# A change to a kernel

A Trainium2 kernel in raw Bass. Each change is traced through the code before it is run; then its result is given, and at the end why.

## The inputs

From the reference program:

~~~python
D_MODEL = 1024
BATCH = 1
SEQ = 256
DEPTH = 2
MIX_WIDTH = 2 * D_MODEL
RET_WIDTH = MIX_WIDTH // 4
SSD_WIDTH = MIX_WIDTH // 2
FOX_WIDTH = MIX_WIDTH // 4
RET_HEAD_DIM = 128
RET_HEADS = RET_WIDTH // RET_HEAD_DIM
SSD_HEAD_DIM = 64
SSD_HEADS = SSD_WIDTH // SSD_HEAD_DIM
SSD_GROUPS = 2
SSD_STATE = 128
CONV_K = 4
CONV_DIM = SSD_WIDTH + 2 * SSD_GROUPS * SSD_STATE
FOX_HEAD_DIM = 64
FOX_HEADS = FOX_WIDTH // FOX_HEAD_DIM
CHUNK = 128
Q_BLOCK = 128
ROPE_BASE = 10000.0
EPS = 1e-6
IN_SIZES = (RET_WIDTH, RET_WIDTH, RET_WIDTH, RET_WIDTH,
            CONV_DIM, SSD_HEADS, SSD_WIDTH,
            FOX_WIDTH, FOX_WIDTH, FOX_WIDTH, FOX_WIDTH,
            FOX_HEADS)
N_IN = sum(IN_SIZES)
IN_OFFSETS = tuple(int(v) for v in np.cumsum(IN_SIZES)[:-1])
GRID_W = 64
CTX_LEN = 256
CONV_DIM_2 = 512
CONV_K_2 = 31
MLSTM_HEADS = 4
MLSTM_DIM = 1024
MLSTM_HEAD_DIM = MLSTM_DIM // MLSTM_HEADS
MLSTM_CHUNK = 64
M_INIT = -1e30
ATTN_HEADS = 8
ATTN_KV_HEADS = 2
def setup_inputs(seed=0):
    out = dict(first_inputs(seed))
    for name, value in second_inputs(seed + 1).items():
        if name != "x":
            out[name + "_2"] = value
    return out
def setup_inputs(seed=0):
    import zlib
    import numpy as np
    out = dict(_drawn_inputs(seed))
    spreads = {}
    factors = {'norm_g': 5.324,
     'conv_b': 6.723,
     'd_skip': 9.439,
     'ssd_norm_g': 8.0,
     'b_forget': 3.666,
     'norm1_w_2': 7.552,
     'norm2_w_2': 6.51,
     'branch_gate_b_2': 8.0,
     'conv_dw_b_2': 8.0,
     'conv_ln_w_2': 8.0,
     'conv_ln_b_2': 8.0,
     'mlstm_norm_w_2': 8.0,
     'q_norm_w_2': 8.0,
     'k_norm_w_2': 8.0,
     'ffn_conv_b_2': 7.051}
    for name, (base, spread) in spreads.items():
        noise = np.random.default_rng([zlib.crc32(name.encode()), seed]).standard_normal(out[name].shape)
        drawn = base * np.exp(spread * noise) if base else spread * noise
        out[name] = jnp.asarray(drawn.astype(out[name].dtype))
    for name, factor in factors.items():
        out[name] = (out[name] * factor).astype(out[name].dtype)
    return out
~~~

## The kernel

This version passes the check below. Parts that the changes do not touch are left out, as marked.

~~~python
from contextlib import ExitStack
import numpy as np
import concourse.bass as bass
from concourse import mybir
F32 = mybir.dt.float32
F32R = mybir.dt.float32r
I32 = mybir.dt.int32
ALU = mybir.AluOpType
ACT = mybir.ActivationFunctionType
AX_X = mybir.AxisListType.X
P = 128
D = 1024
KT = D // P
SEQ = 256
# ... lines 15 to 26 left out
CONV_K, CONV_T = 4, 12
# ... lines 28 to 34 left out
TT = CTX + SEQ
DW_K, DW_T = 31, 4
M_HEADS, M_DH = 4, 256
A_HEADS, A_KV, A_DH = 8, 2, 64
# ... lines 39 to 41 left out
SSD_GATES = (("z", 0), ("rg", 0), ("z", 1), ("rg", 1), ("z", 2), ("fg", 0), ("z", 3), ("fg", 1))
# ... lines 43 to 54 left out
def shape_constants():
# ... lines 56 to 63 left out
    for name, half in (("rota", 64), ("rotb", 32)):
# ... lines 65 to 92 left out
    low = (p[:, None] <= p[None, :])
# ... lines 94 to 144 left out
def conditioning_slots():
    slots = {(blk, l): [("ada", blk, l, s) for s in range(12 * blk)] for blk in (1, 2) for l in range(DEPTH)}
    first = slots[1, 0][4:8] + slots[1, 0][0:4]
# ... lines 148 to 161 left out
    late = slots[2, 1]
# ... lines 163 to 168 left out
def weight_slots(w):
# ... lines 170 to 173 left out
    first, hosts = conditioning_slots()
# ... lines 175 to 181 left out
    for name, parts in main:
# ... lines 183 to 185 left out
def main_slots(w):
# ... lines 187 to 194 left out
    def head_rows(l, s):
        half = w["w_attn_out_2"].shape[1] // A_KV
# ... lines 197 to 208 left out
        for half in range(2):
            for s in range(4):
                yield ("wo", 1, l, s, half), out_rows(l, s, half)
    for l in range(DEPTH):
# ... lines 213 to 226 left out
        for b, (name, nk) in enumerate((("w_conv_out_2", 4), ("w_attn_out_2", 4), ("w_mlstm_out_2", 8))):
            gate = (0, 2, 1)[b]
# ... lines 229 to 242 left out
SPLIT_BUFS = 4
# ... lines 244 to 264 left out
RING, RING_OPEN = 5, 3
# ... lines 266 to 268 left out
def ring_places(names):
    kept = {name: l for l in range(DEPTH) for name in kept_slots(l)}
    order, last = list(range(RING)), [None] * RING
    places, prior, ahead_of_kept = [], [], {}
# ... lines 273 to 280 left out
        last[r] = name
# ... lines 282 to 292 left out
    def step(self, *names):
        self.n += 1
        for name in names:
            self.found[name] = (self.key, self.n)
        return self.sems[self.key], 1
    def wait_ge(self, sem, value):
        if self.seen.get(id(sem), 0) < value:
            self.eng.wait_ge(sem, value)
            self.seen[id(sem)] = value
def program(nc, w, out, known):
# ... lines 303 to 305 left out
    with ctx:
# ... lines 307 to 326 left out
        w_high = sb("w_high", [P, SPLIT_BUFS, KT, P], F32R)
# ... lines 328 to 345 left out
        MIXED_AT, ROW_PARTS_AT = 15152, 23088
        V1_AT, RETP_AT = 4864, 25344
        CACC_AT, MQ_AT, MK_AT, AQ_AT, MO_AT, EM_AT = 2304, 4352, 8448, 16768, 18816, 24960
        MV_AT, PB_AT, FREE_AT = 12544, 20864, 19584
# ... lines 350 to 352 left out
        mixed_low = under([P, 16, SEQ], MIXED_AT)
# ... lines 354 to 357 left out
        h_high = {"one": one_high, "mix": under([P, KT, TT], MV_AT), "gate": under([P, KT, TT], PB_AT), "up": under([P, KT, TT], FREE_AT),
# ... lines 359 to 371 left out
        arena = sb("arena", [P, N_ARENA])
# ... lines 373 to 399 left out
        A = Carve()
# ... lines 401 to 410 left out
        xconv = A(CONV_T, SEQ)
        fv = A(2, 512)
        fgs = A(4, SEQ)
        A.at += -A.at % 16
        assert A.at == MIXED_AT
        mixed = A(16, SEQ)
# ... lines 417 to 444 left out
        def mixed_high(t):
            return ssd_highs[t // 4][:, t % 4, :] if t < KT else one_high[:, t - KT, :]
# ... lines 447 to 521 left out
        split_halves = [(name, j) for name, _ in slots if split_part(name) for j in range(1 if name[0] == "mg" else 2)]
        half_no = {half: n for n, half in enumerate(split_halves)}
# ... lines 524 to 531 left out
        def half_raw(n):
            (name, j), (nk, columns) = split_halves[n], half_size(n)
# ... lines 534 to 536 left out
        def half_high(n):
            nk, columns = half_size(n)
            if columns == 2 * P:
                return w_high[:, n % SPLIT_BUFS, :, :].rearrange("p a b -> p (a b)").rearrange("p (k n) -> p k n", n=columns)
            return w_high[:, n % SPLIT_BUFS, 0:nk, 0:columns]
        def half_low(n):
            (name, j), (nk, columns) = split_halves[n], half_size(n)
            place = ring_low[:, place_of[slot_of[name]], :].rearrange("p (k n) -> p k n", k=KT)
            if columns == 2 * P:
                return place[:, j * nk:(j + 1) * nk, :]
            return place[:, 0:nk, j * P:j * P + columns]
# ... lines 548 to 552 left out
        def when(name):
            if known is None:
                return sems["pe"], 0
            key, value = known[name]
            return sems[key], value
        @block.sync
        def _(sync):
# ... lines 560 to 566 left out
            def load_slot(n):
                name, parts = slots[n]
                if prior_of[n] is not None and prior_of[n][0] == "kept":
                    kept_l = prior_of[n][1]
                    sp.wait_ge(*when(("h_high", "gate", kept_l, KT - 1)))
                    sp.wait_ge(*when(("used", ("bg", kept_l, 0, GATES_WHOLE - 1))))
                elif prior_of[n] is not None:
                    sp.wait_ge(*when(("used", prior_of[n])))
                for nk, c0, nn, src, *place in parts:
                    k0, p0, p1 = (place + [0, 0, P][len(place):])[0:3]
                    load(f"ring{place_of[n]}", slot_view(name)[p0:p1, k0:k0 + nk, c0:c0 + nn], src, ("slot", name))
# ... lines 578 to 589 left out
            for n in range(first_main + 1, len(slots)):
                if slots[n][0] == ("wo", 1, DEPTH - 1, 3, 1):
# ... lines 592 to 608 left out
        def _(tensor):
# ... lines 610 to 613 left out
            def unit(name, banks=None):
# ... lines 615 to 617 left out
                if bank_owner[b] is not None:
# ... lines 619 to 622 left out
            def take(name):
                pe.wait_ge(*when(("slot", name)))
                return slot_view(name)
            def mm(o, a, b, first=True, last=True):
                return tensor.matmul(o, a, b, start=first, stop=last)
            def strip(o, wt, j, rhs, nk=KT, first=True, last=True, k0=0):
# ... lines 629 to 635 stand in the diff
                parts = parts or phase
# ... lines 637 to 651 stand in the diff
                    pe.wait_ge(*when(("h_low",) + parts + (k0 + k,)))
                    i = mm(o, half_high(n)[:, k, :], low[:, k0 + k, lo:end], False, last and k == nk - 1)
                return i
            pe.wait_ge(*when("cst"))
            def group_sum(u, x, n, t, of=KT):
# ... lines 657 to 679 left out
            def first_layer(l):
                u = unit(("ssq1", l))
                for t in range(KT):
                    pe.wait_ge(*when(("sq1", l, t)))
                    i = group_sum(u, (xconv if l else h1)[:, t, :], SEQ, t)
# ... lines 685 to 688 left out
                def project_half(part, s, j, banks=None):
# ... lines 690 to 694 left out
                    i = split_strip(u, name, j, 0, one_low, end=SEQ)
# ... lines 696 to 712 left out
                def project_values(s, tiles):
                    name = ("rv", l, s)
                    if tiles[0] == 0:
# ... lines 716 to 718 left out
                    for k in tiles:
# ... lines 720 to 722 left out
                    if tiles[-1] == KT - 1:
# ... lines 724 to 774 left out
                for b in range(2):
                    for half in range(2):
                        u = unit(("xst", l, b, half))
                        for t in range(4):
                            pe.wait_ge(*when(("xconv", l, half * 4 + t)))
                            i = tensor.transpose(u[:, t * P:(t + 1) * P], xconv[:, half * 4 + t, b * P:(b + 1) * P], ident)
                        i.then_inc(*pe.step(("full", ("xst", l, b, half))))
                for g in range(SSD_GROUPS):
                    u = unit(("cb", l, g))
                    pe.wait_ge(*when(("xconv", l, 8 + g)))
                    pe.wait_ge(*when(("xconv", l, 10 + g)))
                    mm(u[:, 0:SEQ], xconv[:, 8 + g, 0:P], xconv[:, 10 + g, :])
                    mm(u[:, SEQ:CAUSAL], xconv[:, 8 + g, P:SEQ], xconv[:, 10 + g, P:SEQ]).then_inc(*pe.step(("full", ("cb", l, g))))
# ... lines 788 to 809 left out
                def ssd_step(t):
                    project_half(*SSD_GATES[t], 0, GATE_BANKS)
                    for h in (2 * t + 3, 2 * t + 4):
                        if h < SSD_HEADS:
                            ssd_decay(h)
                        if h == 2 * t + 3:
                            if t == KT - 1:
                                fox_scores(0)
                            project_half(*SSD_GATES[t], 1, GATE_BANKS)
# ... lines 819 to 839 left out
                    tensor.transpose(u[:, SEQ:CAUSAL], s[:, SEQ:CAUSAL], ident).then_inc(*pe.step(("full", ("foxt", l, h))))
# ... lines 841 to 852 left out
                def stats():
                    u = unit(("stats", l), FOXO_BANKS)
                    w = SEQ // 4
                    for h in range(RET_HEADS):
                        pe.wait_ge(*when(("retsq", l, h // 2)))
                        group_sum(u[:, h * w:(h + 1) * w], k1[:, h, :], SEQ, 0, 1)
                    for t in range(KT):
                        pe.wait_ge(*when(("usq", l, t)))
                        i = group_sum(u[:, RET_HEADS * w:(RET_HEADS + 1) * w], xconv[:, t, :], SEQ, t)
                    i.then_inc(*pe.step(("full", ("stats", l))))
# ... lines 863 to 867 left out
                    i.then_inc(*pe.step(("full", name)))
                for t in range(KT):
                    ssd_step(t)
                def project_out(s, half, j):
                    name = ("wo", 1, l, s, half)
                    if j == 0:
# ... lines 874 to 880 stand in the diff
                    if h % 2 == 0 and 0 < h < FOX_HEADS - 2:
                        fox_scores(h + 2)
                    if h % 2 == 0 and h:
# ... lines 884 to 891 stand in the diff
                        spread(("retr", l, h - 5), 2 * (h - 5), 2)
                fox_values(FOX_HEADS - 2)
                for s in range(4):
                    for j in range(2):
                        if l == DEPTH - 1 and s == 3:
                            (context_spread if j else context_sums)()
# ... lines 898 to 908 left out
            def result_sums():
                u, ug = unit("ssqf", (5,)), unit("ssqg", (6,))
                for t in range(KT):
                    pe.wait_ge(*when(("sqf", t)))
                    i = group_sum(u, xconv[:, t, :], SEQ, t)
# ... lines 914 to 922 left out
            def second_layer(l):
# ... lines 924 to 937 left out
                def keys(e, tiles):
                    c = slice(e * CTX, e * CTX + SEQ)
                    for k in tiles:
# ... lines 941 to 944 left out
                def values(e, tiles):
                    for k in tiles:
# ... lines 947 to 967 left out
                def project_slot(part, s, lo, branch=()):
                    name = (part, l) + branch + (s,)
                    take(name)
                    for j in range(2):
                        strip_name = (part, l) + branch + (2 * s + j,)
                        u = unit(strip_name)
                        i = split_strip(u[:, lo:TT], name, j, lo)
# ... lines 975 to 978 left out
                def project_values(n, banks=tuple(range(8))):
# ... lines 980 to 987 left out
                    for k in range(KT):
                        pe.wait_ge(*when(("h_high", "back", l, k)))
                        pe.wait_ge(*when(("w_high", halves[k])))
# ... lines 991 to 994 left out
                    for k in range(KT):
                        pe.wait_ge(*when(("w_low", halves[k])))
# ... lines 997 to 1100 left out
                for n in range(len(jobs)):
                    todo = quarters(n, len(jobs))
                    first = 1 if n else len(todo)
# ... lines 1104 to 1297 left out
        def bank(name):
            return ps[:, units[name], :]
        def full(name):
            return ("full", name)
        def read(name):
            return ("read", name)
        @block.scalar
        def _(scalar):
# ... lines 1306 to 1310 left out
            scalar.activation(c_row[:, 0, :], c_row[:, 0, :], ACT.Silu).then_inc(*a.step(("silu", 0)))
            def high_parts(phase, n):
                while split_next[0] <= min(n, last_half[phase]):
                    m = split_next[0]
                    split_next[0] += 1
                    a.wait_ge(*when(("slot", split_halves[m][0])))
                    if m >= SPLIT_BUFS:
                        a.wait_ge(*when(("used_half", m - SPLIT_BUFS)))
                    scalar.activation(half_high(m), half_raw(m), ACT.Copy).then_inc(*a.step(("w_high", m)))
# ... lines 1320 to 1322 left out
            def first_layer(l):
# ... lines 1324 to 1330 left out
                for t in range(KT):
                    a.wait_ge(*when(("x1", l - 1, t) if l else "x_in"))
                    scalar.activation((xconv if l else h1)[:, t, :], xT[:, t, :], ACT.Square).then_inc(*a.step(("sq1", l, t)))
# ... lines 1334 to 1344 left out
                for s in range(2):
# ... lines 1346 to 1348 left out
                    scalar.activation(v1[:, :, s * 256:(s + 1) * 256], bank(("rv", l, s)).rearrange("p (a b) -> p a b", a=2), ACT.Copy).then_inc(*a.step(("v1", l, s), read(("rv", l, s))))
# ... lines 1350 to 1364 left out
                for s in range(2):
                    high_parts(one, half_no[("xbc", l, 0), s])
                    a.wait_ge(*when(full(("fv", l, s))))
                    scalar.activation(fv[:, :, s * 256:(s + 1) * 256], bank(("fv", l, s)).rearrange("p (a b) -> p a b", a=2), ACT.Copy).then_inc(*a.step(("fv", l, s), read(("fv", l, s))))
                def convolved(*tiles):
                    for t in tiles:
                        a.wait_ge(*when(("conv", l, t)))
                        scalar.activation(xconv[:, t, :], xconv[:, t, :], ACT.Silu, bias=col(g1, "conv_b")[:, t:t + 1]).then_inc(*a.step(("xconv", l, t)))
                a.wait_ge(*when("zeros"))
                for s in range(6):
                    high_parts(one, half_no[("xbc", l, s), 1] + 2)
# ... lines 1376 to 1380 left out
                    scalar.activation(xpad[:, 2 * s:2 * s + 2, CONV_K - 1:], bank(("xbc", l, s)).rearrange("p (a b) -> p a b", a=2), ACT.Copy).then_inc(*a.step(("xpad", l, s), read(("xbc", l, s))))
                    convolved(*CONVOLVED.get(("xbc", s), ()))
                for part, dst, scale in (("rq", q1, 1.0), ("rk", k1, RET_DH ** -0.5)):
                    for s in range(2):
                        high_parts(one, half_no[(part, l, s), 1] + 2)
                        a.wait_ge(*when(full((part, l, s))))
                        if l:
                            a.wait_ge(*when(("retn", l - 1, 1)))
                            a.wait_ge(*when(("full", ("stats", l - 1))))
                        scalar.activation(dst[:, 2 * s:2 * s + 2, :].rearrange("p a b -> p (a b)"), bank((part, l, s)), ACT.Copy, scale=scale).then_inc(*a.step(("raw" + part[1], l, s), read((part, l, s))))
                        convolved(*CONVOLVED.get((part, s), ()))
                for s in range(2):
                    high_parts(one, half_no[("fq", l, s), 1] + 2)
                    a.wait_ge(*when(full(("fq", l, s))))
                    scalar.activation(fqT[:, 2 * s:2 * s + 2, :], bank(("fq", l, s)).rearrange("p (a b) -> p a b", a=2), ACT.Copy, scale=FOX_DH ** -0.5).then_inc(*a.step(("fq", l, s), read(("fq", l, s))))
                convolved(*CONVOLVED["fq", 1])
                if l == 0:
                    a.wait_ge(*when("c_rows"))
                    scalar.activation(c_row[:, 1:3, :], c_row[:, 1:3, :], ACT.Silu).then_inc(*a.step(("silu", 1), ("silu", 2)))
                for s in range(2):
                    high_parts(one, half_no[("fk", l, s), 1] + 2)
                    a.wait_ge(*when(full(("fk", l, s))))
                    scalar.activation(fkT[:, 2 * s:2 * s + 2, :], bank(("fk", l, s)).rearrange("p (a b) -> p a b", a=2), ACT.Copy).then_inc(*a.step(("fk", l, s), read(("fk", l, s))))
                for b in range(2):
                    for half in range(2):
                        a.wait_ge(*when(full(("xst", l, b, half))))
                        a.wait_ge(*when(("roped", l, "k", 1)))
                        scalar.activation(xs_tok[:, b, half * 512:(half + 1) * 512], bank(("xst", l, b, half)), ACT.Copy).then_inc(*a.step(("xst", l, b, half), read(("xst", l, b, half))))
                for i2 in range(2):
                    a.wait_ge(*when(("reto", l, i2)))
                    scalar.activation(k1[:, 2 * i2:2 * i2 + 2, :], q1[:, 2 * i2:2 * i2 + 2, :], ACT.Square).then_inc(*a.step(("retsq", l, i2)))
                def gate_highs(part, s):
                    high_parts(one, half_no[(part, l, s), 1] + 2)
                def gate(part, s):
                    dst = {"z": zs, "rg": rgs, "fg": fgs}[part]
                    a.wait_ge(*when(full((part, l, s))))
                    scalar.activation(dst[:, 2 * s:2 * s + 2, :].rearrange("p a b -> p (a b)"), bank((part, l, s)), ACT.Silu).then_inc(*a.step((part, l, s), read((part, l, s))))
                def ssd_exp(h):
                    a.wait_ge(*when(("ssdd", l, h)))
# ... lines 1420 to 1428 stand in the diff
                    ssd_exp(2 * t + 2)
                    ssd_exp(2 * t + 3)
                    gate_highs(*SSD_GATES[t])
                    if t % 2 == 0:
                        for n in range(max(t - 1, 0), t + 1):
                            gate(*SSD_GATES[n])
                    if t > 1:
                        u_done(t - 2)
                def fox_exps(h):
                    hb = h % 2
                    a.wait_ge(*when(("foxm", l, h)))
                    s = fox_s[:, hb, :]
# ... lines 1441 to 1453 stand in the diff
                        scalar.activation(mixed_high(t), mixed[:, t, :], ACT.Copy).then_inc(*a.step(("h_high", "wo1", l, t)))
                for h in range(FOX_HEADS):
                    if h + 1 < FOX_HEADS:
                        fox_exps(h + 1)
                    a.wait_ge(*when(full(("foxt", l, h))))
                    if h >= 2:
                        a.wait_ge(*when(("foxv", l, h - 2)))
                    scalar.activation(fox_pT[:, h % 2, :], bank(("foxt", l, h))[:, 0:CAUSAL], ACT.Copy).then_inc(*a.step(("foxpT", l, h), read(("foxt", l, h))))
                    high_parts(mixing, half_no[("wo", 1, l, 0, 0), 0] + h + 2)
                    if h == 3:
                        a.wait_ge(*when(full(("ssdr", l))))
                        scalar.activation(rms1, bank(("ssdr", l))[:, 0:SEQ], ACT.Copy).then_inc(*a.step(("ssdr", l), read(("ssdr", l))))
                    if h == 1:
                        a.wait_ge(*when(full(("stats", l))))
                        u = bank(("stats", l))
                        ret, ssd = rstd[:, 0:RET_HEADS, :].rearrange("p a b -> p (a b)"), rstd[:, RET_HEADS, :]
                        scalar.activation(ret, u[:, 0:SEQ], ACT.Sqrt, scale=1.0 / RET_DH, bias=eps).then_inc(*a.step())
                        scalar.activation(ssd, u[:, SEQ:SEQ + SEQ // 4], ACT.Sqrt, scale=1.0 / D, bias=eps).then_inc(*a.step(("rstd_root", l), read(("stats", l))))
                    if h == 4:
# ... lines 1473 to 1478 stand in the diff
                        mixed_highs(15)
                high_parts(mixing, last_half[mixing])
            for l in range(DEPTH):
                first_layer(l)
            def modulate(l, i2, e, tiles):
                c0, st = ((0, 1), (CTX, 0))[e]
                a.wait_ge(*when(("gain2", l, i2)))
                for t in tiles:
# ... lines 1487 to 1489 left out
            def result_squares(tiles):
                for t in tiles:
                    a.wait_ge(*when(("x1", DEPTH - 1, t)))
                    scalar.activation(xconv[:, t, :], xT[:, t, :], ACT.Square).then_inc(*a.step(("sqf", t)))
                    scalar.activation(x_gained[:, t, :], xT[:, t, :], ACT.Square, scale=col("p0", "final_g")[:, t:t + 1]).then_inc(*a.step(("sqg", t)))
# ... lines 1495 to 1497 left out
            for t in range(KT):
                scalar.activation(ctx_sq[:, t, :], xcT[:, t, 0:CTX], ACT.Square).then_inc(*a.step(("sqc", t)))
# ... lines 1500 to 1509 left out
            def second_layer(l):
# ... lines 1511 to 1513 left out
                def square(i2, t, c0, c1, added, name):
                    a.wait_ge(*when(added))
                    scalar.activation(normed(l, i2)[:, t, c0:c1], xcT[:, t, c0:c1], ACT.Square).then_inc(*a.step(name))
# ... lines 1517 to 1535 left out
                def norm(i2, lo, streams):
                    if not lo:
# ... lines 1538 to 1541 left out
                        high_parts(*((("mix", l), half_no[("cug", l, 0), 1]) if i2 == 0 else (("up", l), half_no[("upg", l, 0), 1])))
# ... lines 1543 to 1553 left out
                    high_parts(*((("mix", l), half_no[("cug", l, 0), 1]) if i2 == 0 else (("up", l), half_no[("upg", l, 0), 1])))
                norm(0, 0, [(CTX, 0), (0, 1)])
                a.wait_ge(*when(full(("ak", l))))
                scalar.activation(ak, bank(("ak", l)), ACT.Copy).then_inc(*a.step(("akraw", l), read(("ak", l))))
                a.wait_ge(*when(full(("av", l))))
                scalar.activation(av.rearrange("p a b -> p (a b)"), bank(("av", l)), ACT.Copy).then_inc(*a.step(("av", l), read(("av", l))))
                mix = ("mix", l)
                for s in range(2):
                    for j in range(2):
                        t = 2 * s + j
                        high_parts(mix, half_no[("cug", l, s), j] + 2)
# ... lines 1565 to 1570 left out
                high_parts(mix, half_no[("mg", l), 0] + 2)
                a.wait_ge(*when(full(("mgraw", l))))
                scalar.activation(g_raw, bank(("mgraw", l))[0:16, :], ACT.Copy).then_inc(*a.step(("g_raw", l), read(("mgraw", l))))
                def keys(t):
                    high_parts(mix, half_no[("mk", l, t // 2), t % 2] + 2)
                    a.wait_ge(*when(full(("mk", l, t))))
                    scalar.activation(mk[:, t, :], bank(("mk", l, t)), ACT.Copy, scale=M_DH ** -0.5).then_inc(*a.step(("mk", l, t), read(("mk", l, t))))
# ... lines 1578 to 1593 left out
                for t in range(4):
                    high_parts(mix, half_no[("aq", l, t // 2), t % 2] + 2)
                    a.wait_ge(*when(full(("aq", l, t))))
                    scalar.activation(aq[:, t, lo:TT], bank(("aq", l, t))[:, lo:TT], ACT.Copy).then_inc(*a.step(("aqraw", l, t), read(("aq", l, t))))
                a.wait_ge(*when(("aqraw", l, 3)))
                a.wait_ge(*when(("glu", l, DW_T - 1)))
                scalar.activation(qk_sq(0), ak, ACT.Square).then_inc(*a.step(("aksq", l)))
                for t in range(4):
                    scalar.activation(qk_sq(t + 1)[:, lo:TT], aq[:, t, lo:TT], ACT.Square).then_inc(*a.step(("aqsq", l, t)))
                for t in range(KT):
                    high_parts(("back", l), half_no[("mq", l, t // 2), t % 2] + 2)
                    a.wait_ge(*when(full(("mq", l, t))))
                    scalar.activation(mq[:, t, lo:TT], bank(("mq", l, t))[:, lo:TT], ACT.Copy).then_inc(*a.step(("mq", l, t), read(("mq", l, t))))
# ... lines 1607 to 1611 left out
                    if t >= 4:
                        for name in ahead_of_kept[l]:
                            a.wait_ge(*when(("used", name)))
                        for k in range(2 * t - 8, 2 * t - 6):
                            a.wait_ge(*when(("h_high", "mix", l, k)))
                            scalar.activation(h_keep[:, k, :], h_high["mix"][:, k, :].bitcast(F32), ACT.Copy).then_inc(*a.step(("h_high", "back", l, k)))
                high_parts(("back", l), half_no[("mv", l, 1), 0])
                def values(quarter):
                    s, b2, b = quarter // 4, quarter // 2 % 2, quarter % 2
                    if b:
                        a.wait_ge(*when(full(("mv", l, s, b2))))
                        scalar.activation(mv[:, 2 * b2:2 * b2 + 2, s, 0:M_DH], bank(("mv", l, s, b2)).rearrange("p (a b) -> p a b", a=2), ACT.Copy).then_inc(*a.step(("mv", l, s, b2), read(("mv", l, s, b2))))
# ... lines 1624 to 1639 left out
                def turned(n):
                    h, c0, nk = jobs[n]
                    for b in range(2):
# ... lines 1643 to 1645 left out
                        scalar.activation(att_pT[:, n % 4, 0:nk // P, b * P:(b + 1) * P], bank(("attt", l, n, b))[:, 0:nk].rearrange("p (a b) -> p a b", b=P), ACT.Copy).then_inc(*a.step(("attpT", l, n, b), read(("attt", l, n, b))))
                exps(0)
                for n in range(len(jobs)):
# ... lines 1649 to 1651 left out
                    first = 1 if n else len(todo)
# ... lines 1653 to 1659 left out
                def squares(hd):
# ... lines 1661 to 1663 left out
                    for t in range(lo // P, 4):
                        x = (em, rr[:, 1, :])[t // 2][:, t % 2 * M_DH:(t % 2 + 1) * M_DH]
                        scalar.activation(x, m_tok(hd, t), ACT.Square, accum_out=m_sq[:, t, hd:hd + 1]).then_inc(*a.step(("mhsq", l, hd)))
# ... lines 1667 to 1685 left out
                for hd in range(M_HEADS):
                    for t in range(lo // P, 4):
                        scalar.activation(m_tok(hd, t), m_tok(hd, t), ACT.Copy, scale=m_sq[:, t, hd:hd + 1]).then_inc(*a.step(("mhs", l, hd)))
                    if hd == 1:
                        high_parts(("back", l), half_no[("bg", l, 0, 1), 1])
                for t in range(DW_T):
                    a.wait_ge(*when(("mhs", l, M_HEADS - 1)))
                    a.wait_ge(*when(("lnc", l, t)))
                    scalar.activation(mv_sq[:, t, lo:TT], cacc[:, t, lo:TT], ACT.Square).then_inc(*a.step(("lnsq", l, t)))
                def branch_gate(n):
                    b, t = n // KT, n % KT
                    gate = (0, 2, 1)[b]
# ... lines 1698 to 1701 left out
                    scalar.activation(sgt[:, n // 2 % 2, n % 2, lo:TT], bank(("bg", l, b, t))[:, lo:TT], ACT.Sigmoid, bias=col(g2, "branch_gate_b_2")[:, gate * KT + t:gate * KT + t + 1]).then_inc(*a.step(("bgs", l, b, t), read(("bg", l, b, t))))
# ... lines 1703 to 1705 left out
                for t in range(DW_T):
                    a.wait_ge(*when(("lnn", l, t)))
                    scalar.activation(cacc[:, t, lo:TT], cacc[:, t, lo:TT], ACT.Silu, scale=col(g2, "conv_ln_w_2")[:, t:t + 1], bias=col(g2, "conv_ln_b_2")[:, t:t + 1]).then_inc(*a.step(("ln", l, t)))
# ... lines 1709 to 1716 left out
                def gates(s):
                    for j in range(2):
# ... lines 1719 to 1721 left out
                        scalar.activation(o, o, ACT.Silu, bias=col(f"p2d_{l}", "ffn_conv_b_2")[:, FT + t:FT + t + 1]).then_inc(*a.step(("ugs", l, t)))
                for s in range(11):
                    for part, name in enumerate(("upa", "upg")):
                        for j in range(2):
# ... lines 1726 to 1733 left out
                            scalar.activation(o, bank((name, l, t))[:, lo:TT].rearrange("p (a b) -> p a b", b=SEQ), ACT.Copy).then_inc(*a.step(("upad", l, s, part, j), read((name, l, t))))
# ... lines 1735 to 1741 left out
        def _(gpsimd):
            p = Steps(gpsimd, "pool", sems, found)
            def back_lows(l):
                first = half_no[("mv", l, 0), 0]
                for n in range(first, last_half["back", l] + 1):
                    if l and split_halves[n][0][0] == "mo" and split_halves[n][1]:
                        continue
                    p.wait_ge(*when(("w_high", n)))
                    nk = half_size(n)[0] // 2
                    for part in (slice(0, nk), slice(nk, 2 * nk)):
                        gpsimd.tensor_tensor(half_low(n)[:, part, :], half_raw(n)[:, part, :], half_high(n)[:, part, :].bitcast(F32), ALU.subtract).then_inc(*p.step(("w_low", n)))
                    if n == first + 1:
                        p.wait_ge(*when(full(("mq", l, KT - 1))))
                        p.wait_ge(*when(("h_high", "back", l, KT - 1)))
# ... lines 1756 to 1759 left out
        def _(vector):
# ... lines 1761 to 1783 left out
            def ada_tile(slot, j):
# ... lines 1785 to 1790 left out
                for stream in streams:
                    v.wait_ge(*when(("silu", stream)))
                    last = stream == streams[-1]
# ... lines 1794 to 1798 left out
                    vector.tensor_tensor_reduce(out=place if last else ada_dot[:, :], in0=place, in1=c_row[:, stream, :], scale=1.0, scalar=bias[:, t:t + 1], op0=ALU.mult, op1=ALU.add, accum_out=o).then_inc(*v.step(*([("mod", blk, l, t), ("used", slot)] if last else [dotted[-1]])))
            def ada_tiles(host, j):
                for slot in ada_hosts.get(host, ()):
                    ada_tile(slot, j)
            def first_layer(l):
# ... lines 1804 to 1828 left out
                def weights_low(part, s, halves=(0, 1)):
                    for j in halves:
# ... lines 1831 to 1836 left out
                        v.wait_ge(*when(("w_high", n)))
                        vector.tensor_tensor(half_low(n), half_raw(n), half_high(n).bitcast(F32), ALU.subtract).then_inc(*v.step(("w_low", n)))
                for t in range(KT):
                    v.wait_ge(*when(("h1", l, t)))
                    vector.tensor_copy(one_high[:, t, :], h1[:, t, :]).then_inc(*v.step(("h_high", "one", l, t)))
# ... lines 1842 to 1878 left out
                for t in range(KT):
                    v.wait_ge(*when(("h_high", "one", l, t)))
# ... lines 1881 to 1915 left out
                def conv(t):
                    v.wait_ge(*when(("xpad", l, t // 2)))
                    if l:
                        v.wait_ge(*when(full(("stats", l - 1))))
                    for k in range(CONV_K):
                        wk = col(g1, "conv_w")[:, k * CONV_T + t:k * CONV_T + t + 1]
                        x = xpad[:, t, k:k + SEQ]
                        last = (("conv", l, t),) if k == CONV_K - 1 else ()
                        if k == 0:
                            vector.tensor_scalar(xconv[:, t, :], x, wk, None, ALU.mult, ALU.bypass).then_inc(*v.step(("cv", l, t, k)))
                        else:
                            v.wait_ge(*when(("cv", l, t, k - 1)))
                            vector.scalar_tensor_tensor(out=xconv[:, t, :], in0=x, scalar=wk, in1=xconv[:, t, :], op0=ALU.mult, op1=ALU.add).then_inc(*v.step(("cv", l, t, k), *last))
# ... lines 1929 to 1942 left out
                weights_low(*SSD_GATES[0])
# ... lines 1944 to 1967 left out
                def ssd_out(t):
                    v.wait_ge(*when(full(("ssdy", l, t))))
                    v.wait_ge(*when(("xconv", l, t)))
                    v.wait_ge(*when(("z", l, t // 2)))
                    y = xconv[:, t, :]
                    vector.scalar_tensor_tensor(out=y, in0=y, scalar=dskip[:, l, t:t + 1], in1=bank(("ssdy", l, t))[:, 0:SEQ], op0=ALU.mult, op1=ALU.add).then_inc(*v.step(("y", l, t), read(("ssdy", l, t))))
                    v.wait_ge(*when(("y", l, t)))
# ... lines 1975 to 1980 stand in the diff
                def fox_logits(h):
                    hb = h % 2
                    v.wait_ge(*when(full(("foxs", l, h))))
                    if h >= 2:
                        v.wait_ge(*when(full(("foxt", l, h - 2))))
                    u, s, bar = bank(("foxs", l, h)), fox_s[:, hb, :], b1c[:, (RET_HEADS + 1) * CAUSAL:]
                    vector.scalar_tensor_tensor(out=s[:, 0:P], in0=u[:, 0:P], scalar=fcol[:, 0, h:h + 1], in1=bar[:, 0:P], op0=ALU.add, op1=ALU.add).then_inc(*v.step())
                    vector.scalar_tensor_tensor(out=s[:, P:CAUSAL], in0=u[:, P:CAUSAL], scalar=fcol[:, 1, h:h + 1], in1=bar[:, P:CAUSAL], op0=ALU.add, op1=ALU.add).then_inc(*v.step(("foxl", l, h), read(("foxs", l, h))))
                    v.wait_ge(*when(("foxl", l, h)))
                    vector.tensor_reduce(fox_nm[:, hb, 0:1], s[:, 0:P], AX_X, ALU.max, negate=True).then_inc(*v.step())
                    vector.tensor_reduce(fox_nm[:, hb, 1:2], s[:, P:CAUSAL], AX_X, ALU.max, negate=True).then_inc(*v.step(("foxm", l, h)))
# ... lines 1992 to 1999 left out
                for t in range(KT):
# ... lines 2001 to 2004 left out
                    if t + 1 < KT:
                        weights_low(*SSD_GATES[t + 1])
                    else:
                        fox_logits(0)
                    if t:
                        ssd_out(t - 1)
# ... lines 2011 to 2018 stand in the diff
                    vector.tensor_tensor(mixed[:, 12 + t, :], bank(("foxo", l, t))[:, 0:SEQ], fgs[:, t, :], ALU.mult).then_inc(*v.step(("mixed", l, 12 + t), read(("foxo", l, t))))
                def mixed_lows(*tiles):
                    for t in tiles:
                        v.wait_ge(*when(("h_high", "wo1", l, t)))
                        vector.tensor_tensor(mixed_low[:, t, :], mixed[:, t, :], mixed_high(t).bitcast(F32), ALU.subtract).then_inc(*v.step(("h_low", "wo1", l, t)))
                def ret_mix(i2):
                    v.wait_ge(*when(full(("retr", l, i2))))
                    v.wait_ge(*when(("rg", l, i2)))
                    o = q1[:, 2 * i2:2 * i2 + 2, :].rearrange("p a b -> p (a b)")
                    vector.tensor_tensor(o, o, bank(("retr", l, i2)), ALU.mult).then_inc(*v.step(("retn", l, i2), read(("retr", l, i2))))
# ... lines 2029 to 2039 stand in the diff
                    if half == 0:
                        v.wait_ge(*when(("ssdr", l)))
                        v.wait_ge(*when(full(("stats", l))))
                    for j in range(2):
                        t = 2 * s + j
                        u, x, gate = bank(("wo1", l, s, half))[:, j * SEQ:(j + 1) * SEQ], xT[:, t, :], mod1[:, l, 16 + t:17 + t]
                        last = [read(("wo1", l, s, half))] if j else []
                        if half:
                            v.wait_ge(*when(("x1", l, t, 0)))
                            vector.scalar_tensor_tensor(out=x, in0=u, scalar=gate, in1=x, op0=ALU.mult, op1=ALU.add).then_inc(*v.step(("x1", l, t), *last))
                        else:
                            vector.scalar_tensor_tensor(out=xconv[:, t, :], in0=u, scalar=gate, in1=rms1, op0=ALU.mult, op1=ALU.mult).then_inc(*v.step(("wo1_ssd", l, t), *last))
# ... lines 2052 to 2060 stand in the diff
                            fox_logits(h + 1)
                        fox_prob(h)
                    weights_low_out(h + 1)
                    if h == 2:
                        v.wait_ge(*when(("rstd_root", l)))
                        vector.reciprocal(rstd, rstd).then_inc(*v.step(("rstd_col", l)))
                    if h in (3, 5, 7):
                        fox_out(h // 2 - 1)
                    if h in (5, 7):
                        mixed_lows(12 + h // 2 - 2)
                    if h in (4, 6):
# ... lines 2072 to 2081 stand in the diff
                if l + 1 < DEPTH:
                    v.wait_ge(*when(("foxpT", l, FOX_HEADS - 1)))
                    v.wait_ge(*when(full(("foxo", l, 3))))
                    vector.memset(xpad[:, :, 0:CONV_K - 1], 0.0).then_inc(*v.step(("pads", l + 1)))
                for s in range(4):
                    for n in range(max(11, 10 + 2 * s), min(12 + 2 * s, 16)):
                        weights_low_out(n)
# ... lines 2089 to 2098 left out
            def context_norm(tiles):
                if tiles[0] == 0:
# ... lines 2101 to 2104 left out
                    v.wait_ge(*when(full(("fg", DEPTH - 1, 1))))
                else:
                    v.wait_ge(*when(("used", ("wo", 1, DEPTH - 1, 3, 1))))
                for t in tiles:
                    vector.tensor_tensor(hT[:, t, 0:CTX], xcT[:, t, 0:CTX], bank("nbc")[:, 0:CTX], ALU.mult).then_inc(*v.step(("xn2", 0, 0, t, 0), *([read("nbc")] if t == KT - 1 else [])))
            def half_norm(l, i2, add):
# ... lines 2111 to 2114 left out
                def scale(e, tiles):
                    c = slice(e * CTX, e * CTX + SEQ)
                    v.wait_ge(*when(full(("nb", l, i2, e))))
                    for t in tiles:
# ... lines 2119 to 2144 left out
            def second_layer(l):
# ... lines 2146 to 2176 left out
                def split_high(phase, ready, lo):
                    for t in range(KT):
                        v.wait_ge(*when(ready + (t,)))
                        vector.tensor_copy(high_parts_of(phase, l)[:, t, lo:TT], normed(l, phase == "up")[:, t, lo:TT]).then_inc(*v.step(("h_high", phase, l, t)))
                def split_low(phase, last_use, lo):
                    for t in range(KT):
                        v.wait_ge(*when(("av_used", l, t) if phase == "mix" else full(last_use)))
                        v.wait_ge(*when(("h_high", phase, l, t)))
                        vector.tensor_tensor(low_parts_of(phase, l)[:, t, lo:TT], normed(l, phase == "up")[:, t, lo:TT], high_parts_of(phase, l)[:, t, lo:TT].bitcast(F32), ALU.subtract).then_inc(*v.step(*[("h_low", name, l, t) for name in ([phase, "back", "gate"] if phase == "mix" else [phase])]))
                def low_part(n):
                    if n <= last_half[split_part(split_halves[n][0])]:
                        if split_halves[n][0][0] != "bg":
                            ada_tiles(*split_halves[n])
                        v.wait_ge(*when(("w_high", n)))
                        vector.tensor_tensor(half_low(n), half_raw(n), half_high(n).bitcast(F32), ALU.subtract).then_inc(*v.step(("w_low", n)))
# ... lines 2192 to 2199 left out
                first = 1 if lo else 0
                def glu(t):
                    v.wait_ge(*when(("sigg", l, t)))
                    v.wait_ge(*when(full(("cua", l, t))))
                    vector.tensor_tensor(glup[:, t, first:2, side:side + SEQ], bank(("cua", l, t))[:, lo:TT].rearrange("p (a b) -> p a b", b=SEQ), (em, dn)[t % 2][:, lo:TT].rearrange("p (a b) -> p a b", b=SEQ), ALU.mult).then_inc(*v.step(("glu", l, t), read(("cua", l, t))))
# ... lines 2205 to 2364 left out
                def m_masks(hd, d):
                    for s in range(4):
                        x = pbuf[:, d, s, s * P:(s + 1) * P]
                        v.wait_ge(*when(("mw", l, hd, d, s)))
                        if s * P >= lo:
                            vector.tensor_tensor(x, x, const("low" if d == 0 else "up"), ALU.mult).then_inc(*v.step(("mp", l, hd, d, s)))
                        else:
                            found[("mp", l, hd, d, s)] = found[("mw", l, hd, d, s)]
                def m_outs(hd, d):
                    tiles = range(lo // P, 4)
# ... lines 2375 to 2430 left out
                def branch_parts(part, x, t0, high, low):
                    v.wait_ge(*when(("lnn", l, DW_T - 1)))
                    for k in range(4):
# ... lines 2434 to 2436 left out
                        vector.tensor_copy(high[:, k, lo:TT], x[:, t, lo:TT]).then_inc(*v.step(("h_high", part, l, t)))
                        v.wait_ge(*when(("h_high", part, l, t)))
                        vector.tensor_tensor(low[:, t, lo:TT], x[:, t, lo:TT], high[:, k, lo:TT].bitcast(F32), ALU.subtract).then_inc(*v.step(("h_low", part, l, t)))
                for t in range(DW_T):
                    v.wait_ge(*when(("ln", l, t)))
                    vector.tensor_copy(mh_highs[l][0][:, t, lo:TT], cacc[:, t, lo:TT]).then_inc(*v.step(("h_high", "ln", l, t)))
                    v.wait_ge(*when(("h_high", "ln", l, t)))
# ... lines 2444 to 2448 left out
                    vector.tensor_copy(high_parts_of("gate", l)[:, t, lo:TT], h_keep[:, t, lo:TT].bitcast(F32)).then_inc(*v.step(("h_high", "gate", l, t)))
                for b in range(3):
                    for t in range(KT):
# ... lines 2452 to 2480 left out
                        if b == 2:
                            high = merged_highs[l][t // 4][:, t % 4, lo:TT]
                            v.wait_ge(*when(("merged", l, t)))
                            vector.tensor_copy(high, o).then_inc(*v.step(("h_high", "wo2", l, t)))
# ... lines 2485 to 2609 left out
~~~

## The check

Each version is built for the chip and then run in the instruction-level simulator with its race detector on. The run must end, and the outputs must be finite and agree with the reference within bounds. A version can fail by a data race, a semaphore race, a deadlock, NaN or inf, wrong values, a read of memory that it has not written, or a refusal by the build. The simulator fills memory that was never written with NaN and refuses most reads of bytes that still belong to an earlier tile.

## Change 1, to the kernel above

~~~diff
--- before.py
+++ after.py
@@ -629,7 +629,7 @@
                 for k in range(nk):
                     i = mm(o, wt[:, k, j * P:(j + 1) * P], rhs(k0 + k), first and k == 0, last and k == nk - 1)
                 return i
-            def split_strip(o, name, j, lo, low=None, k0=0, first=True, last=True, end=TT, high=None, parts=None, ahead_of_lows=None, ahead_of_last=None):
+            def split_strip(o, name, j, lo, low=None, k0=0, first=True, last=True, end=TT, high=None, parts=None, ahead_of_lows=None, ahead_of_last=None, late=0):
                 n = half_no[name, j]
                 nk = half_size(n)[0]
                 phase = split_part(name)
@@ -637,15 +637,16 @@
                 low = low_parts_of(*phase) if low is None else low
                 def high_tile(k):
                     return high_parts_of(*phase)[:, k0 + k, lo:end] if high is None else high[k][:, lo:end]
-                pe.wait_ge(*when(("w_high", n)))
-                for k in range(nk):
-                    pe.wait_ge(*when(("h_high",) + parts + (k0 + k,)))
-                    mm(o, half_high(n)[:, k, :], high_tile(k), first and k == 0, False)
-                if ahead_of_lows is not None:
-                    ahead_of_lows()
-                pe.wait_ge(*when(("w_low", n)))
-                for k in range(nk):
-                    mm(o, half_low(n)[:, k, :], high_tile(k), False, False)
+                for tiles in (range(nk - late), range(nk - late, nk)):
+                    for k in tiles:
+                        pe.wait_ge(*when(("w_high", n)))
+                        pe.wait_ge(*when(("h_high",) + parts + (k0 + k,)))
+                        mm(o, half_high(n)[:, k, :], high_tile(k), first and k == 0, False)
+                    if ahead_of_lows is not None and len(tiles) == nk:
+                        ahead_of_lows()
+                    for k in tiles:
+                        pe.wait_ge(*when(("w_low", n)))
+                        mm(o, half_low(n)[:, k, :], high_tile(k), False, False)
                 if ahead_of_last is not None:
                     ahead_of_last()
                 for k in range(nk):
@@ -874,7 +875,7 @@
                         take(name)
                         unit(("wo1", l, s, half), FOX_BANKS if half else WO_BANKS)
                     u = ps[:, units[("wo1", l, s, half)], j * SEQ:(j + 1) * SEQ]
-                    i = split_strip(u, name, j, 0, mixed_low, half * KT, end=SEQ, high=[mixed_high(half * KT + k) for k in range(KT)])
+                    i = split_strip(u, name, j, 0, mixed_low, half * KT, end=SEQ, high=[mixed_high(half * KT + k) for k in range(KT)], late=1 if (s, j) == (0, 0) else 0)
                     i.then_inc(*pe.step(("used_half", half_no[name, j]), *([("full", ("wo1", l, s, half)), ("used", name)] if j else [])))
                 for h in range(FOX_HEADS):
                     fox_turn(h)
@@ -884,8 +885,8 @@
                         fox_values(h - 2)
                     project_out(h // 2, 0, h % 2)
                     if h == 0:
+                        stats()
                         fox_scores(2)
-                        stats()
                     if h == 2:
                         spread(("ssdr", l), RET_HEADS, 1)
                     if h in (5, 6):
@@ -1420,9 +1421,9 @@
                     scalar.activation(ssd_e[:, h % 4, :], ssd_e[:, h % 4, :], ACT.Exp).then_inc(*a.step(("ssde", l, h)))
                 def u_done(t):
                     a.wait_ge(*when(("u", l, t)))
-                    scalar.activation(xconv[:, t, :], mixed[:, t, :], ACT.Square).then_inc(*a.step(("usq", l, t)))
                     a.wait_ge(*when(("retv", l, RET_HEADS - 1)))
                     scalar.activation(mixed_high(t), mixed[:, t, :], ACT.Copy, scale=col(g1, "ssd_norm_g")[:, t:t + 1]).then_inc(*a.step(("h_high", "wo1", l, t)))
+                    scalar.activation(xconv[:, t, :], mixed[:, t, :], ACT.Square).then_inc(*a.step(("usq", l, t)))
                 ssd_exp(0)
                 ssd_exp(1)
                 for t in range(KT - 1):
@@ -1441,13 +1442,16 @@
                     scalar.activation(s[:, 0:P], s[:, 0:P], ACT.Exp, bias=fox_nm[:, hb, 0:1], accum_out=fox_sum[:, hb, 0:1]).then_inc(*a.step())
                     scalar.activation(s[:, P:CAUSAL], s[:, P:CAUSAL], ACT.Exp, bias=fox_nm[:, hb, 1:2], accum_out=fox_sum[:, hb, 1:2]).then_inc(*a.step(("foxe", l, h)))
                 u_done(5)
+                gate_highs(*SSD_GATES[7])
                 fox_exps(0)
-                gate_highs(*SSD_GATES[7])
-                gate(*SSD_GATES[7])
                 u_done(6)
                 mixing = ("wo1", l)
+                high_parts(mixing, half_no[("wo", 1, l, 0, 0), 0])
+                u_done(7)
                 high_parts(mixing, half_no[("wo", 1, l, 0, 0), 1])
-                u_done(7)
+                last_gate = fgs[:, 2:4, :].rearrange("p a b -> p (a b)")
+                a.wait_ge(*when(full(("fg", l, 1))))
+                scalar.activation(last_gate, bank(("fg", l, 1)), ACT.Copy).then_inc(*a.step(("fg_raw", l), read(("fg", l, 1))))
                 def mixed_highs(*tiles):
                     for t in tiles:
                         a.wait_ge(*when(("mixed", l, t)))
@@ -1473,6 +1477,8 @@
                         mixed_highs(12)
                     if h == 6:
                         mixed_highs(13)
+                        a.wait_ge(*when(("fg_raw", l)))
+                        scalar.activation(last_gate, last_gate, ACT.Silu).then_inc(*a.step(("fg", l, 1)))
                     if h == 7:
                         mixed_highs(8, 9, 10, 11, 14)
                         high_parts(mixing, half_no[("wo", 1, l, 0, 1), 1])
@@ -1975,6 +1981,7 @@
                     vector.tensor_tensor(mixed[:, t, :], zs[:, t, :], y, ALU.mult).then_inc(*v.step(("u", l, t)))
                 def ssd_low(t):
                     v.wait_ge(*when(("h_high", "wo1", l, t)))
+                    v.wait_ge(*when(("usq", l, t)))
                     vector.scalar_tensor_tensor(out=mixed_low[:, t, :], in0=mixed[:, t, :], scalar=col(g1, "ssd_norm_g")[:, t:t + 1], in1=mixed_high(t).bitcast(F32), op0=ALU.mult, op1=ALU.subtract).then_inc(*v.step(("h_low", "wo1", l, t)))
                 ssd_exponent(0)
                 ssd_exponent(1)
@@ -2011,8 +2018,6 @@
                     if t > 2:
                         ssd_low(t - 3)
                 fox_prob(0)
-                ssd_low(5)
-                fox_logits(1)
                 def fox_out(t):
                     v.wait_ge(*when(full(("foxo", l, t))))
                     v.wait_ge(*when(("fg", l, t // 2)))
@@ -2029,11 +2034,14 @@
                     v.wait_ge(*when(("retn", l, i2)))
                     t = KT + 2 * i2
                     vector.tensor_tensor(mixed[:, t:t + 2, :].rearrange("p a b -> p (a b)"), o, rgs[:, 2 * i2:2 * i2 + 2, :].rearrange("p a b -> p (a b)"), ALU.mult).then_inc(*v.step(("mixed", l, t), ("mixed", l, t + 1)))
-                def weights_low_out(n):
+                def weights_low_out(n, dots_last=False):
                     n += half_no[("wo", 1, l, 0, 0), 0]
-                    ada_tiles(*split_halves[n])
+                    if not dots_last:
+                        ada_tiles(*split_halves[n])
                     v.wait_ge(*when(("w_high", n)))
                     vector.tensor_tensor(half_low(n), half_raw(n), half_high(n).bitcast(F32), ALU.subtract).then_inc(*v.step(("w_low", n)))
+                    if dots_last:
+                        ada_tiles(*split_halves[n])
                 def add_out(s, half):
                     v.wait_ge(*when(full(("wo1", l, s, half))))
                     v.wait_ge(*when(("mod", 1, l, 23)))
@@ -2052,9 +2060,10 @@
                             v.wait_ge(*when(("wo1_ssd", l, t)))
                             vector.tensor_tensor(x, x, xconv[:, t, :], ALU.add).then_inc(*v.step(("x1", l, t, 0)))
                 ssd_out(7)
-                ssd_low(6)
-                weights_low_out(0)
-                ssd_low(7)
+                weights_low_out(0, True)
+                for t in (5, 6, 7):
+                    ssd_low(t)
+                fox_logits(1)
                 for h in range(FOX_HEADS):
                     if h:
                         if h + 1 < FOX_HEADS:
@@ -2072,10 +2081,10 @@
                         add_out(h // 2 - 2, 0)
                     if h in (6, 7):
                         ret_mix(h - 6)
-                mixed_lows(8, 9, 10, 11, 14)
-                weights_low_out(9)
+                mixed_lows(8, 9, 10, 11)
                 fox_out(3)
-                mixed_lows(15)
+                mixed_lows(14, 15)
+                weights_low_out(9, True)
                 add_out(2, 0)
                 weights_low_out(10)
                 add_out(3, 0)
~~~

### Trace

1. The hunks, in order.
 - `split_strip` gains `late`; its high and raw-low passes run over two tile ranges. It touches the strip's PSUM bank and the waits on `w_high`, `h_high` and `w_low`.
 - `project_out` passes `late=1` for (s, j) = (0, 0), for both values of half.
 - On TensorE at h == 0, `stats()` now precedes `fox_scores(2)`.
 - `u_done` writes `mixed_high(t)` before the square that signals `usq`.
 - ScalarE prologue: `gate_highs` moves ahead of `fox_exps(0)`, `u_done(7)` moves between wo halves 0 and 1, and gate 7 becomes a raw Copy signalling `fg_raw`.
 - Its Silu, in place on `fgs[:, 2:4, :]`, runs at h == 6.
 - `ssd_low` gains a wait on `usq`.
 - `ssd_low(5)` and `fox_logits(1)` move later on VectorE. `weights_low_out` gains `dots_last`, used for n = 0 and n = 9.
 - After the loop, `mixed_lows(14)` moves behind `fox_out(3)`, and `weights_low_out(9)` moves behind `mixed_lows(14, 15)`.

2. `split_strip` by hand, with nk = 8. At late = 0 the ranges are 0..7 and range(8, 8). `len(tiles) == nk` holds for the first only, so `ahead_of_lows` fires once, at its old place; the second range is empty. At late = 1 the ranges are 0..6 and 7. k = 0 issues with `first and k == 0` true, k = 1..6 accumulate, then seven low-weight products, then k = 7 high and low with start False. The last loop over `low` still stops on `k == nk - 1`. One start opens the group. PSUM accumulates where the bits are set, and all products write the same columns, so the sum has the same terms. The j = 1 start clears the bank's bits, not its data, and j = 0 is already complete. Every tile has its `h_high` wait, and `w_low` is awaited before the first low product. `late` and `ahead_of_lows` are never combined in a printed call.

3. Does the square now lose its source? `mixed_low = under([P, 16, SEQ], MIXED_AT)` and `assert A.at == MIXED_AT` put `mixed_low` on the bytes of `mixed`. `ssd_low(t)` overwrites `mixed[:, t, :]`, which `usq` reads after `h_high` has been signalled. Waiting on `h_high` alone would race. The added `v.wait_ge(*when(("usq", l, t)))` covers exactly that read, and it stands before the write.

4. Other users of the moved square. It writes `xconv[:, t, :]`, last read by VectorE's product that signals `u`, and `u_done` waits on `u` first. Its readers are in `stats`, with a `usq` wait per t. The later VectorE write to `xconv` (`wo1_ssd`) follows the wait on full stats. The square now sits behind the `retv` wait, but the copy beside it already had that wait on the same queue.

5. Is there a cycle on ScalarE before the heads? The order is u_done(5), highs of gate 7, fox_exps(0), u_done(6), wo half 0, u_done(7), wo half 1, wait full(fg 1), Copy. `gate_highs(*SSD_GATES[6])` reached half_no[z3, 1] + 2, which is fg1's last half if halves follow gate order, and VectorE's `weights_low(*SSD_GATES[7])` at t = 6 needs those highs anyway. fox_exps(0) needs foxm 0 from VectorE's t = 7 pass, fed by `fox_scores(0)` in `ssd_step(7)`. u(6) comes from `ssd_out(6)` in the same pass. By that order wo half 0 needs used_half of z3 half 0, and half 1 that of z3 half 1; both precede the end of `ssd_step(7)`.

6. u(7) comes from `ssd_out(7)`, after `fox_prob(0)`, which needs only foxe 0. ssd_low(5) and fox_logits(1) no longer stand ahead of it. Could TensorE need fg1's bank, now released only after u_done(7), to produce ssdy 7? That would be a cycle. The gates pass `GATE_BANKS` explicitly; the list itself and the unit call for ssdy are left out, so no printed line shows a shared bank. The analogous question for foxs 1, whose read also moved behind u(7), has the same limit.

7. VectorE next: weights_low_out(0) waits w_high of half 0, issued on ScalarE before u_done(7). Its dots then run. ssd_low(5..7) need `h_high` and `usq`, all on ScalarE before the fg1 wait. fox_logits(1) needs foxs 1; calls fox_scores(0), (2), (4), (6) cover heads in pairs, so it is filled in step 7. ScalarE reaches fox_exps(1) after the fg1 Copy. TensorE's head-0 project needs w_low 0 and h_low 0..7, all before VectorE's loop. No arrow turns back.

8. `stats()` before `fox_scores(2)`: it needs retsq and usq 0..7, independent of foxs 2. VectorE's `fox_logits(2)` at h = 1 waits for foxs 2, issued after stats; ScalarE's head-1 read of stats follows fox_exps(2). If fox_scores(2) took stats' bank, that would close a loop, yet stats uses `FOXO_BANKS`, a separately named group from `FOX_BANKS` and `WO_BANKS`. The contents are left out.

9. Gate 7 itself. The Copy reads bank fg 1 after full and steps `read(("fg", l, 1))`, so the bank's next owner waits for that read. Does anything read `fgs[2:4]` between raw and Silu? fox_out(0) and (1) use tiles 0 and 1, hence fg 0. fox_out(2) at VectorE h = 7 waits `("fg", l, 1)`, whose only step is now the Silu. The Silu waits `fg_raw`; a same-engine read after write is not safe from queue order alone. SBUF fp32 in place is legal on ScalarE. At h = 6 it follows mixed_highs(13), which needs mixed 13 from fox_out(1) at VectorE h = 5: earlier, so it is met. In layer 1 the Copy overwrites tiles read by layer 0's fox_out(3), which precedes the x1 updates that layer 1 starts from.

10. The tail. ScalarE at h = 7 needs high 9, which needs used_half of wo half 5; then mixed 8..11 from ret_mix at 6 and 7, and mixed 14 from fox_out(2); then mixed_highs(15), needing fox_out(3). VectorE reaches fox_out(3) after lows 8..11 only. foxo 3 comes from `fox_values(FOX_HEADS - 2)` after TensorE's head loop, which used wo halves 0..7 only. So the later w_low 9 blocks nobody there. mixed_lows(14, 15) keep their `h_high` waits, and fox_out(3) writes tile 15 alone.

11. Deferred dots. `ada_tile` releases `used` for its slot later than before. For n = 0 the only new wait ahead is w_high of wo half 0, so a cycle needs that slot's load to wait on its own hosted ada slot. With `RING = 5` the prior occupant is normally several slots back; the order is left out. For n = 9, fox_out(3) and mixed_lows need halves 0..9 only, the last being the host slot already loaded for half 8. `mod 23` is awaited by add_out(0, 0) at h = 4, past the n = 0 dots.

12. Weighing: nothing printed fails. The riskiest new access is the square of `mixed[:, t, :]` against `mixed_low` over the same bytes, closed by the wait on `("usq", l, t)` in `ssd_low`. The remaining risk is a deadlock through unprinted bank lists or ring order. The forecast is a pass.

Verdict before the run: it passes the check (chance of passing: 82 in 100).

### Result

The version passed the check. It also gave the right result on a Trainium2 chip.

## Why change 1 passed

A near version failed with a data race:

~~~text
RaceCondition: Single-core race (core 0)
WRITE(parts_4_15152) without proper synchronization with prior op READ(arena) which is Activation instruction #140, but this WRITE is only synchronized with Activation instructions through #139.
Prior Instruction I-15395 : ACT Activation out=[dt.float32@arena_set+11044:[[27040, 128], [1, 256]]] in=[dt.float32@arena_set+16176:[[27040, 128], [1, 256]], 0, 1, 0] func=ActivationFunctionType.Square  update:S[act_steps]++1
[cut]
~~~

From that version to this one:

~~~diff
--- before.py
+++ after.py
@@ -1450,4 +1450,7 @@
                 u_done(7)
                 high_parts(mixing, half_no[("wo", 1, l, 0, 0), 1])
+                last_gate = fgs[:, 2:4, :].rearrange("p a b -> p (a b)")
+                a.wait_ge(*when(full(("fg", l, 1))))
+                scalar.activation(last_gate, bank(("fg", l, 1)), ACT.Copy).then_inc(*a.step(("fg_raw", l), read(("fg", l, 1))))
                 def mixed_highs(*tiles):
                     for t in tiles:
@@ -1475,5 +1478,6 @@
                     if h == 6:
                         mixed_highs(13)
-                        gate(*SSD_GATES[7])
+                        a.wait_ge(*when(("fg_raw", l)))
+                        scalar.activation(last_gate, last_gate, ACT.Silu).then_inc(*a.step(("fg", l, 1)))
                     if h == 7:
                         mixed_highs(8, 9, 10, 11, 14)
@@ -1978,4 +1982,5 @@
                 def ssd_low(t):
                     v.wait_ge(*when(("h_high", "wo1", l, t)))
+                    v.wait_ge(*when(("usq", l, t)))
                     vector.scalar_tensor_tensor(out=mixed_low[:, t, :], in0=mixed[:, t, :], scalar=col(g1, "ssd_norm_g")[:, t:t + 1], in1=mixed_high(t).bitcast(F32), op0=ALU.mult, op1=ALU.subtract).then_inc(*v.step(("h_low", "wo1", l, t)))
                 ssd_exponent(0)
~~~

The delicate place is `u_done`. It now issues the Copy that signals `h_high` before the Square that reads `mixed[:, t, :]` and signals `usq`. `mixed_low` is `under([P, 16, SEQ], MIXED_AT)` and `assert A.at == MIXED_AT` puts `mixed` on the same bytes, so `ssd_low(t)` overwrites what the Square reads. An `h_high` wait alone covers only the Copy.

In the kernel before the change the Square stood ahead of the Copy on ScalarE, so the later `h_high` step covered it too. Here `v.wait_ge(*when(("usq", l, t)))` does so.

The near version lacks that wait. Its message names a Square with input at `arena_set+16176`, which is 1024 past 15152: tile 4 at 256 elements a tile. The write to `parts_4_15152` is synchronized with Activation only through #139, while the Square is #140. #139 is likely the Copy issued just before it. The output at 11044 is likely `xconv` tile 4.

The deciding rule comes from the message: a wait for one Activation increment does not cover the instruction issued after it. Both the simulator and the chip ran this version correctly. The near version's behaviour on a chip was not run.

The trace in hindsight. The forecast was right. Step 3 decided it: "Waiting on `h_high` alone would race" is what the near version's message reports, and the step closes it with the `usq` wait. Steps 5, 6, 8 and 11 rested partly on left-out lines: the order of halves, the bank lists behind `GATE_BANKS` and `FOXO_BANKS`, the bank of `ssdy`, and the ring order. The pass settles their deadlock doubts for this build: the bank of fg 1 held until after `u_done(7)`, the later read of foxs 1, `stats()` ahead of `fox_scores(2)`, and the deferred dots.

To carry over. When a change moves a read behind the instruction whose semaphore step licenses an overwrite of the same bytes, check that the overwriting engine also waits for the moved read's own step or for a later compute step of the reading engine. Aliased views such as `mixed` and `mixed_low` must be matched by address, not by name.
